# A change to a kernel

A Trainium2 kernel in raw Bass. Each change is traced through the code before it is run; then its result is given, and at the end why.

## The inputs

From the reference program:

~~~python
D_MODEL = 2048
BATCH = 1
SEQ = 512
DEPTH = 2
GRID_W = 64
CTX_LEN = 256
HEAD_DIM = 128
HALF_DIM = HEAD_DIM // 2
AXIS_FREQS = HEAD_DIM // 4
ROPE_THETA = 10000.0
N_HEADS_A = 8
N_KV_A = 2
N_HEADS_B = 8
N_KV_B = 2
G_A = N_HEADS_A // N_KV_A
G_B = N_HEADS_B // N_KV_B
Q_BLOCK = 128
WINDOW = 128
BAND = Q_BLOCK + 2 * WINDOW
ATTN_SCALE = HEAD_DIM ** -0.5
NEG_INF = -1e30
Q_W = (N_HEADS_A + N_HEADS_B) * HEAD_DIM
KV_A_W = N_KV_A * HEAD_DIM
KV_B_W = N_KV_B * HEAD_DIM
KV_W = 2 * KV_A_W + 2 * KV_B_W
ATTN_WIDTH = Q_W
EVEN_IN = Q_W + KV_W + ATTN_WIDTH
POOL_WIDTH = D_MODEL
POOL_SIZES = (2, 4, 8, 16)
N_POOL_GROUPS = len(POOL_SIZES)
POOL_GROUP = POOL_WIDTH // N_POOL_GROUPS
ODD_IN = 2 * POOL_WIDTH
EPS = 1e-6
N_EVEN = (DEPTH + 1) // 2
N_ODD = DEPTH // 2
DEPTH_2 = 1
SB_HEADS = D_MODEL // (2 * HEAD_DIM)
RET_HEADS = D_MODEL // (2 * HEAD_DIM)
SB_WIDTH = SB_HEADS * HEAD_DIM
RET_WIDTH = RET_HEADS * HEAD_DIM
MIX_WIDTH = SB_WIDTH + RET_WIDTH
RET_CHUNK = 128
def setup_inputs(seed=0):
    out = dict(first_inputs(seed))
    for name, value in second_inputs(seed + 1).items():
        if name != "x":
            out[name + "_2"] = value
    return out
def setup_inputs(seed=0):
    import zlib
    import numpy as np
    out = dict(_drawn_inputs(seed))
    spreads = {}
    factors = {'ev_pre_g': 2.772,
     'ev_post_g': 3.002,
     'ev_q_norm': 8.0,
     'ev_k_norm': 8.0,
     'ev_sink': 8.0,
     'od_post_g': 3.659,
     'norm_gain_2': 4.48,
     'sb_q_gain_2': 8.0,
     'sb_k_gain_2': 8.0,
     'ret_norm_gain_2': 8.0}
    for name, (base, spread) in spreads.items():
        noise = np.random.default_rng([zlib.crc32(name.encode()), seed]).standard_normal(out[name].shape)
        drawn = base * np.exp(spread * noise) if base else spread * noise
        out[name] = __import__('jax').numpy.asarray(drawn.astype(out[name].dtype))
    for name, factor in factors.items():
        out[name] = (out[name] * factor).astype(out[name].dtype)
    return out
~~~

## The kernel

This version passes the check below. Parts that the changes do not touch are left out, as marked.

~~~python
from contextlib import ExitStack
import concourse.bass as bass
from concourse import mybir
F32 = mybir.dt.float32
F32R = mybir.dt.float32r
ALU = mybir.AluOpType
ACT = mybir.ActivationFunctionType
AX_X = mybir.AxisListType.X
P = 128
D = 2048
KT = 16
SEQ = 512
CTX = 256
EPS = 1e-6
SCALE = 128.0 ** -0.5
NAT_LOG_EXP = 6
INPUTS = [
    "x", "c", "ctx", "c_ctx", "ev_mod_w", "ev_mod_b", "ev_pre_g", "ev_post_g", "ev_w_in", "ev_q_norm",
    "ev_k_norm", "ev_sink", "ev_w_out", "od_mod_w", "od_mod_b", "od_pre_g", "od_post_g", "od_w_in",
    "od_pool_w", "od_pool_scale", "od_w_out", "c_2", "w_ada_2", "b_ada_2", "norm_gain_2", "w_in_2",
    "sb_q_gain_2", "sb_k_gain_2", "ret_norm_gain_2", "w_out_2",
]
SMALL = [[("c", 0, 16), ("c_ctx", 16, 16), ("c_2", 32, 16), ("ev_pre_g", 48, 16), ("ev_post_g", 64, 16),
# ... lines 24 to 27 left out
TABLES = ["t_sq", "t_mask", "t_sb", "t_r4", "t_rope_a", "t_rope_b", "t_rcnt", "t_decay"]
class Sig:
    def __init__(self, sem):
        self.sem, self.n, self.value = sem, 0, {}
    def up(self, *keys, by=1):
        self.n += by
        for k in keys:
            self.value[k] = self.n
        return self.sem, by
class Count:
    def then_inc(self, sem, by):
        return self
    def matmul(self, *a, **k):
        return self
# ... lines 42 to 44 left out
    def __init__(self, eng, real):
        self.o, self.real, self.past = eng, real, {}
    def wait_ge(self, sig, key):
        if self.real:
            v = sig.value[key]
            if v > self.past.get(sig.sem.name, 0):
                self.o.wait_ge(sig.sem, v)
                self.past[sig.sem.name] = v
def program(nc, T, out):
    with ExitStack() as ctx:
        build(nc, ctx, T, out)
def build(nc, ctx, T, out):
    base = nc.sbuf_base
    end = nc.sbuf_usable_end
    arena = ctx.enter_context(nc.sbuf_tensor("arena", [P, (end - base) // 4 - 64], F32))
    del arena
    top = [(base + 63) // 64 * 64]
    def place(name, shape, dt, at=None):
        size = 4
        for s in shape[1:]:
            size *= s
        if at is None:
            at = top[0]
            top[0] += (size + 31) // 32 * 32
            assert top[0] <= end - 32, (name, top[0], end)
        return nc.alloc_sbuf_tensor_at(name, list(shape), dt, offset=at), at
    HHI, h0 = place("HHI", [P, KT, SEQ], F32R)
    HLO, _ = place("HLO", [P, KT, SEQ], F32R)
    Y, y0 = place("Y", [P, KT, SEQ], F32)
    CT, _ = place("CT", [P, KT, CTX], F32, y0)
    CLO, _ = place("CLO", [P, KT, CTX], F32R, y0)
    CHI, _ = place("CHI", [P, KT, CTX], F32R, y0 + 4 * KT * CTX)
    XN = [place(f"XN{i}", [P, D], F32, h0 + 4 * i * D)[0] for i in range(6)]
    LATE = [place(f"LATE{i}", [P, 4, 256], F32, h0 + 4 * SEQ * (KT + 8 + 2 * i))[0] for i in range(4)]
    NR, NS = 3, 3
    RAW = [place(f"RAW{i}", [P, 4, 256], F32)[0] for i in range(NR)]
    WHI = [place(f"WHI{i}", [P, 4, 256], F32R)[0] for i in range(NS)]
    WLO = [place(f"WLO{i}", [P, 4, 256], F32R)[0] for i in range(NS)]
    MRAW = [place(f"MRAW{i}", [P, 4, 256], F32)[0] for i in range(2)]
    MACC = [place(f"MACC{i}", [P, 256], F32)[0] for i in range(2)]
    d0 = top[0]
    SQ2 = [place(f"SQ{i}", [P, SEQ], F32)[0] for i in range(2)]
    TM, _ = place("TM", [P, SEQ], F32)
    TY, _ = place("TY", [P, SEQ], F32)
    TT_, _ = place("TT", [P, SEQ], F32)
    DUMP, _ = place("DUMP", [P, D], F32, d0)
    RB, _ = place("RB", [P, 6, P], F32, d0 - 2048)
    IDN, _ = place("IDN", [P, P], F32)
    ONE, _ = place("ONE", [P, P], F32)
    CS, _ = place("CS", [P, SEQ], F32)
    SN, _ = place("SN", [P, SEQ], F32)
    MK, _ = place("MK", [P, 3, P], F32)
    COL, _ = place("COL", [P, 304], F32)
    MOD, _ = place("MOD", [P, 3, 48], F32)
    MODX, _ = place("MODX", [P, 32], F32)
    SC, _ = place("SC", [P, 48], F32)
    SM, _ = place("SM", [P, 64], F32)
    s0 = top[0]
    room = end - 32 - s0
    def scratch(name, shape, dt, off):
        size = 4
        for s in shape[1:]:
            size *= s
        assert off + size <= room, (name, off, size, room)
        return place(name, shape, dt, s0 + off)[0]
    K1 = 1024
    PR = scratch("PR", [P, 3, P], F32, 46 * K1 - 1536)
    KTA = scratch("KTA", [P, 4, 768], F32, 0)
    VV = scratch("VV", [P, 6, 512], F32, 12 * K1)
    PB = [scratch(f"PB{i}", [P, 768], F32, 24 * K1 + i * 3 * K1) for i in range(2)]
    PT = scratch("PT", [P, 6, SEQ], F32, 30 * K1)
    QR = scratch("QR", [P, 2, SEQ], F32, 42 * K1)
    MORE = [scratch(f"MORE{i}", [P, 4, 256], F32, 32 * K1 + i * 4 * K1) for i in range(2)]
    ROW = [scratch(f"ROW{i}", [P, 256], F32, 40 * K1 + i * K1) for i in range(2)]
    RS = scratch("RS", [P, 32], F32, 44 * K1)
    SC32 = scratch("SC32", [P, KT, 32], F32, 42 * K1)
    YSQ = [scratch(f"YSQ{i}", [P, SEQ], F32, 32 * K1 + i * 2 * K1) for i in range(2)]
    XY = [scratch(f"XY{i}", [P, SEQ], F32, 36 * K1 + i * 2 * K1) for i in range(2)]
    SUMS = [scratch(f"SUM{i}", [P, SEQ], F32, 40 * K1 + i * 2 * K1) for i in range(3)]
    XR = scratch("XR", [P, KT, SEQ], F32, 0)
    UP = [scratch(f"UP{i}", [P, 4, 544], F32, i * 8704) for i in range(3)]
    PHI = scratch("PHI", [P, 4, SEQ], F32R, 26112)
    PLO = scratch("PLO", [P, 4, SEQ], F32R, 26112 + 8192)
    RC = scratch("RC", [P, SEQ], F32, 26112 + 16384)
# ... lines 129 to 131 left out
    SPH = scratch("SPH", [P, 1280], F32R, 24 * K1)
    SPL = scratch("SPL", [P, 1280], F32R, 29 * K1)
    DK = scratch("DK", [P, SEQ], F32, 24 * K1)
    LS = scratch("LS", [P, SEQ], F32, 34 * K1)
    LSB = scratch("LSB", [P, SEQ], F32, 36 * K1)
    WB = [scratch(f"WB{i}", [P, SEQ], F32, 38 * K1 + i * 2 * K1) for i in range(2)]
    TA = [scratch(f"TA{i}", [P, SEQ], F32, 42 * K1 + i * 2 * K1) for i in range(2)]
    TRIR = scratch("TRIR", [P, P], F32R, 46 * K1)
    ONER = scratch("ONER", [P, P], F32R, 46 * K1 + 512)
    XO = [scratch(f"XO{i}", [P, SEQ], F32, 32 * K1 + i * 2 * K1) for i in range(4)]
    LS2 = [LS, LSB]
    SQ4 = SQ2 + [TM, TT_]
    ROOT1, ROOT2, NORM2 = COL[:, 12:16], COL[:, 32:36], COL[:, 36:40]
    OFF = {3: 0, 2: 128, 1: 384, 0: 768}
    def bank(name, n=512):
        return ctx.enter_context(nc.psum_tensor(name, [P, n], F32))
    G = [[bank("G0"), bank("G1")], [bank("G2"), bank("G3")]]
    S = bank("S", 1024)
    TB = bank("TB")
    OB = bank("OB")
    def sig(name):
        return Sig(ctx.enter_context(nc.semaphore("s_" + name)))
    raw = [sig(f"raw{i}") for i in range(NR)]
    mraw = [sig(f"mraw{i}") for i in range(8)]
    par, sel, cst, rope, tri, spill, rcd, dkd = map(sig, ("par", "sel", "cst", "rope", "tri", "spill", "rc", "dk"))
    xnd = [sig(f"xn{i}") for i in range(6)]
# ... lines 158 to 160 left out
    def on_chip(*names):
        made = [sig(n) for n in names]
        sigs.extend(made)
        return made
    p_col, p_xt, p_stat, p_row, p_cols, p_gemm, p_red, p_score, p_turn, p_pv = on_chip(
        "p_col", "p_xt", "p_stat", "p_row", "p_cols", "p_gemm", "p_red", "p_score", "p_turn", "p_pv")
    p_z, p_cum, p_sv, p_out = on_chip("p_z", "p_cum", "p_sv", "p_out")
    a_intro, a_whi, a_xt, a_sq, a_rs, a_row, a_h, a_ev, a_exp, a_turn, a_silu, a_sqy = on_chip(
        "a_intro", "a_whi", "a_xt", "a_sq", "a_rs", "a_row", "a_h", "a_ev", "a_exp", "a_turn", "a_silu", "a_sqy")
    a_ph, a_st, a_out, a_sum = on_chip("a_ph", "a_st", "a_out", "a_sum")
    v_intro, v_wlo, v_xt, v_rs, v_xn, v_cols, v_h, v_acc, v_msum, v_mod, v_nr, v_sm, v_gate, v_silu = on_chip(
        "v_intro", "v_wlo", "v_xt", "v_rs", "v_xn", "v_cols", "v_h", "v_acc", "v_msum", "v_mod", "v_nr", "v_sm", "v_gate",
        "v_silu")
# ... lines 174 to 176 left out
    XS = nc.dram_tensor("x_spill", [P, KT, SEQ], F32)
    MUL, ADD, SUB, MAX, MIN = ALU.mult, ALU.add, ALU.subtract, ALU.max, ALU.min
    def f(t):
        return t.bitcast(F32)
    def weight(w, n0, nk=KT, k0=0):
        return [w[(k0 + c) * P:(k0 + c + 4) * P, n0:n0 + 256].rearrange("(t p) n -> p t n", p=P)
                for c in range(0, nk, 4)]
    def out_units(w):
        a, b = weight(w, 0), weight(w, 256)
        return [a[:3] + b[:3] + a[3:] + b[3:]] + [weight(w, 256 * i) for i in range(2, 8)]
    def pool_units(g):
        return [weight(T["od_pool_w"][0, g], 0, 4), weight(T["od_pool_w"][0, g], 256, 4)]
    ev_w, od_w, w2 = T["ev_w_in"][0], T["od_w_in"][0], T["w_in_2"][0]
    def both(w, n0, n1):
        return [c for two in zip(weight(w, n0), weight(w, n1)) for c in two]
# ... lines 192 to 230 left out
    TWO = [(0, 0), (0, 4), (0, 8), (1, 0), (1, 4), (1, 8), (0, 12), (1, 12)]
    def added_by_pool(k):
        return k > 3
    def x_done(layer, k):
        return (g_ux, (layer, k)) if added_by_pool(k) else (v_ux, (layer, k, 2))
    def banded(h):
        return h >= 8
    def kv_of(h):
        return h // 4 if h < 8 else 2 + (h - 8) // 4
    def score_jobs(h, qt):
        if not banded(h):
            return 0, [(j, j * P) for j in range(6)]
        t0, t1 = max(0, qt - 1), min(3, qt + 1)
        n = t1 - t0 + 1
        lo = 512 - n * P
        return lo, [(t0 + j, lo + j * P) for j in range(n)] + [(4, 512), (5, 640)]
    def pooled_in(g):
        return 2 if g % 2 == 0 else 1
    def make_plan():
# ... lines 250 to 256 left out
        def put(*stage):
            todo.append(stage)
        def load_next():
            if at["load"] < len(chunks):
                put("load", at["load"])
                at["load"] += 1
        def split_next():
            put("split", at["split"])
            at["split"] += 1
            load_next()
        def step(gens):
            for g in list(gens):
                if next(g, False) is False and g in background:
                    background.remove(g)
        def finish(g):
            if g in background:
                for _ in g:
                    pass
                background.remove(g)
        def gated(pair):
            while gates[pair]:
                finish(gates[pair].pop())
# ... lines 279 to 294 left out
        def gemm(kind, layer, quiet=False):
            pair = at["pair"] % 2
            gated(pair)
            def work(u, i, c, last):
                for nt in range(2):
                    for jj in range(2):
                        put("mm", kind, layer, u, i, c, nt, jj, pair, last)
                        step(background)
            return unit(work, quiet), pair
# ... lines 304 to 327 left out
            def work(u, i, c, last):
                uu, k0 = TWO[c]
                pair = (first + uu) % 2
                if c == 3:
                    gated(pair)
                if c == 6:
                    tail()
                for nt in range(2):
                    for jj in range(2):
                        put("mm2", "y", layer, u, i, uu, k0, nt, jj, pair)
                        step(background)
            return unit(work), first
        def gemm_tok(layer, tiles, pair):
            def work(u, i, c, last):
                for t in range(tiles):
                    put("mt", layer, u, i, c, t, pair, last, t == tiles - 1)
                    step(background)
            return unit(work)
# ... lines 346 to 363 left out
        def reduce_pending():
            while pending:
                t = pending.pop()
                put("mod_sum", t)
                summed.add(t)
        def need_mods(t):
            while t not in summed:
                next(mods)
# ... lines 372 to 412 left out
        def pieces(i):
            keys = [[(k, "k", nt) for nt in range(2)] for k in (2 * i, 2 * i + 1)]
            values = [[(k, "v", t) for t in range(3)] for k in (2 * i, 2 * i + 1)]
            if i == 7:
                return keys[0] + keys[1] + values[0] + values[1]
            return keys[0] + values[0] + keys[1] + values[1]
        def kv_piece(k, what, part):
            put("kv", k, what, part)
            if k % 4 == 3 and part == (1 if what == "k" else 2):
                split_next()
        prologue()
        def norm_rope(key, stat):
            if stat:
                put("nr_square", key)
                yield
                yield
                put("nr_stat", key)
                yield
            else:
                yield
            put("nr_apply", key)
            yield
        def chain(gens):
            for g in gens:
                for _ in g:
                    yield
        for nt in range(2):
# ... lines 440 to 445 left out
        u, pair = gemm("hc", 1)
        finish(task)
        for nt in range(2):
# ... lines 449 to 451 left out
        pair = at["pair"] % 2
# ... lines 453 to 456 left out
        def silu_pair(layer, k0, pair, u):
            for nt in range(2):
                put("silu_a", layer, k0 + nt, pair, nt, u)
                yield
                yield
                put("silu_b", layer, k0 + nt, pair, nt, u)
                if nt == 0:
                    yield
                    yield
        def silu(*args):
            g = silu_pair(*args)
            gates[args[2]].append(g)
            background.append(g)
        def pair_task(p):
            for i in range(2):
                for _ in norm_rope(("q", 2 * p + i), p < 4):
                    yield
            yield
            events = {}
            def later(t, *stage):
                events.setdefault(t, []).append(stage)
            for n in range(8):
                later(3 * n, "rows", n)
            t = 0
            while events:
                for what, *a in reversed(events.pop(t, [])):
                    if what == "rows":
                        i, qt = divmod(a[0], 4)
                        h, n = 2 * p + i, 8 * p + a[0]
                        scored.append(n)
                        put("score", h, qt)
                        reduce_pending()
                        put("softmax", h, qt, n)
                        two = len(score_jobs(h, qt)[1]) > 4
                        late = 1 if a[0] % 4 == 0 else 0
                        later(t + 4 + late, "turn", h, qt, n, 0, not two)
                        if two:
                            later(t + 5 + late, "turn", h, qt, n, 1, True)
                        if qt == 3:
                            later(t + 7, "pv", h)
                    elif what == "pv":
                        put("pv", *a)
                        later(t + 1, "gate", *a)
                    else:
                        put(what, *a)
                t += 1
                yield
# ... lines 504 to 517 left out
            def tail():
                for g in list(background):
                    finish(g)
                for k in range(12, KT):
                    put("y_split", layer, k, h_unit)
                for q in range(4):
                    put("x_back", layer, q)
# ... lines 525 to 545 left out
        def products(layer, tiles, apart):
            for k in tiles:
                for _ in range(apart):
                    yield
                put("o_more", layer, k)
                if k == 13:
                    for _ in range(7):
                        yield
                    put("o_sums", layer)
# ... lines 555 to 557 left out
            def tiles():
                for k in range(0, KT, 2):
                    for j in ((0, 1), (2, 3, 4, 5))[k // 2] if k < 4 else (k + 2, k + 3):
                        if j < KT:
                            put("x_add", layer - 1, j)
                    if k % 4 == 2:
                        put("x_keep", layer, k // 4)
                    put("tile", layer, k, h_unit)
                    if k > 2:
                        yield
                        yield
            return gemm_dual(layer, tiles())
        def write_out(q):
            for i in range(4):
                put("x_out", q, i)
                yield
# ... lines 574 to 595 left out
        def pool_product(g):
            mix_last[g] = at["unit"] + 1
            for uu in range(2):
                u, pair = gemm("p", g)
                for nt in range(2):
                    gated(0)
                    gated(1)
                    put("mix_gate", g, 2 * uu + nt, pair, nt, u)
# ... lines 604 to 631 left out
        def timed(events):
            t = 0
            while events:
                for stage in events.pop(t, []):
                    put(*stage)
                t += 1
                yield
# ... lines 639 to 712 left out
        for _ in write_out(3):
# ... lines 714 to 716 left out
    plan = make_plan()
    def rows_of(key):
        what, n = key
        if what == "k":
            return KTA[:, n, 0:SEQ], SEQ, COL[:, 153:154]
        if what == "kc":
            return KTA[:, n, SEQ:768], CTX, COL[:, 153:154]
        if what == "q":
            return QR[:, n % 2, :], SEQ, COL[:, 152:153]
        if what == "q3":
            return Q2[n // 2 % 2][:, n % 2, :], SEQ, COL[:, 154:155]
        return K2[n // 2 % 2][:, n % 2, :], SEQ, COL[:, 155:156]
    def runs_of(part):
        runs = []
        for x, (j, c0) in enumerate(part):
            if runs and runs[-1][1] + runs[-1][2] == j:
                runs[-1][2] += 1
            else:
                runs.append([x, j, 1])
        return runs
    def operand(kind, layer, k):
        if kind == "p":
            return PHI[:, k, :], PLO[:, k, :], (v_pool, (layer, "lo", 3))
        if kind == "y":
            return HHI[:, k, :], HLO[:, k, :], (v_ysp, (layer, k))
        return HHI[:, k, :], HLO[:, k, :], ((v_h, ("x", k)) if layer == 1 else (v_tile, (layer, k)))
    def z_bank(kt):
        return S[:, kt % 2 * 512 + kt * P:kt % 2 * 512 + 512]
    def level_of(g, level):
        lo, hi, cur, sh = 1, 544, 1, 1
        for _ in range(level):
            lo, hi, cur, sh = lo + sh, hi - sh, 3 - cur, 2 * sh
        return cur, 3 - cur, lo + sh, hi - sh, sh
    def sp_program(e):
        e.o.dma_start(PR[:, :, :], T["small"].rearrange("a p n -> p a n")).then_inc(*par.up("par", by=16))
        e.o.dma_start(IDN[:, :], T["t_sq"][0]).then_inc(*cst.up("idn", by=16))
        e.o.dma_start(ONE[:, :], T["t_sq"][1]).then_inc(*cst.up("cst", by=16))
        for n in range(6):
            src = T["ctx"][0, n * P:(n + 1) * P, :] if n < 2 else T["x"][0, (n - 2) * P:(n - 1) * P, :]
# ... lines 756 to 779 left out
        def add(o, a, b):
            return e.o.tensor_tensor(o, a, b, ADD)
        def scratch_free(layer):
            if layer == 1:
                e.wait_ge(p_pv, 15)
            elif layer == 2:
                e.wait_ge(p_gemm, ("mix", 3))
                e.wait_ge(v_pool, (3, "lo", 3))
            else:
                e.wait_ge(p_sv, (15, "end"))
                e.wait_ge(v_gate, (3, 15))
# ... lines 791 to 878 left out
    def act_program(e):
        sq = [None, None]
        chain = None
        ls = [None, None]
        cum = None
        def af(o, i, fn, bias=0.0, scale=1.0):
            return e.o.activation(o, i, fn, bias=bias, scale=scale)
        def cp(o, i, scale=1.0):
            return e.o.activation(o, i, ACT.Copy, scale=scale)
        def scratch_free(layer):
            if layer == 1:
                e.wait_ge(p_pv, 15)
            else:
                e.wait_ge(p_gemm, ("mix", 3))
                e.wait_ge(v_pool, (3, "lo", 3))
        def rstd(key, stat, n, bank, count):
            e.wait_ge(p_stat, stat)
            e.wait_ge(v_intro, "eps")
            if chain:
                e.wait_ge(*chain)
            af(TY[:, 0:n], bank, ACT.Ln, SM[:, 50:51], 1.0 / count).then_inc(*a_rs.up((key, 1)))
            e.wait_ge(a_rs, (key, 1))
            af(TY[:, 0:n], TY[:, 0:n], ACT.Exp, 0.0, -0.5).then_inc(*a_rs.up((key, 2)))
# ... lines 902 to 914 left out
        for stage, *a in plan:
# ... lines 916 to 929 left out
            elif stage == "x_rstd":
                e.wait_ge(a_sum, 5)
                e.wait_ge(v_intro, "eps")
                af(RS[:, 6:12], RS[:, 0:6], ACT.Ln, SM[:, 50:51], 1.0 / D).then_inc(*a_rs.up(("in", 1)))
                e.wait_ge(a_rs, ("in", 1))
                af(RS[:, 6:12], RS[:, 6:12], ACT.Exp, 0.0, -0.5).then_inc(*a_rs.up(("in", 2)))
            elif stage == "x_cast":
                e.wait_ge(p_xt, "cast")
                cp(TT_[:, 0:CTX], OB[:, 0:CTX]).then_inc(*a_xt.up("cast"))
            elif stage == "row_copy":
                n, = a
                e.wait_ge(p_row, 4 * n + 3)
                if n >= 2:
                    e.wait_ge(p_cols, n - 2)
                cp(ROW[n % 2][:, :], S[:, 512:768]).then_inc(*a_row.up(n))
            elif stage == "h_pair":
                i, = a
                for k in (2 * i, 2 * i + 1):
                    e.wait_ge(v_h, ("x", k, "full"))
                    e.wait_ge(p_xt, (5, 3))
                    e.o.activation(HHI[:, k, :], SQ2[k % 2][:, :], ACT.Identity,
                                   bias=MOD[:, 0, k:k + 1]).then_inc(*a_h.up(("x", k)))
                for k in (2 * i, 2 * i + 1):
                    e.wait_ge(v_h, ("c", k, "full"))
                    e.o.activation(CHI[:, k, :], TM[:, k % 2 * CTX:k % 2 * CTX + CTX], ACT.Identity,
                                   bias=MODX[:, k:k + 1]).then_inc(*a_h.up(("c", k)))
                    sq[k % 2] = v_h, ("x", k)
                chain = v_h, ("x", 15, "full")
            elif stage == "split":
                i, = a
                e.wait_ge(raw[i % NR], i)
                if i >= NS:
                    e.wait_ge(p_gemm, i - NS)
                cp(WHI[i % NS][:, :, :], RAW[i % NR][:, :, :]).then_inc(*a_whi.up(i))
            elif stage == "k_copy":
                side, nt, pair, u = a
# ... lines 966 to 968 left out
                e.wait_ge(spill, 1)
                cp(KTA[:, kh, 0:SEQ], G[pair][nt][:, :]).then_inc(*a_ev.up(("k", kh)))
                cp(KTA[:, kh, SEQ:768], OB[:, nt * CTX:(nt + 1) * CTX]).then_inc(*a_ev.up(("kc", kh)))
            elif stage == "v_copy":
                side, i, pair, u = a
                e.wait_ge(p_gemm, (u, 1) if side else (u, "v"))
                bank = G[pair][i] if i < 2 else OB if side else S
                cp(VV[:, 2 * i:2 * i + 2, side * 256:side * 256 + 256],
                   bank[:, 0:512].rearrange("p (t n) -> p t n", t=2)).then_inc(*a_ev.up(("v", side, i)))
            elif stage == "nr_square":
                key, = a
                t, n, _ = rows_of(key)
                e.wait_ge(a_ev, key)
                e.wait_ge(*sq[1])
                af(SQ2[1][:, 0:n], t, ACT.Square).then_inc(*a_sq.up(key))
                sq[1] = p_stat, key
            elif stage == "nr_stat":
                key, = a
                n = rows_of(key)[1]
                rstd(key, key, n, TB[:, 0:n], 128)
            elif stage == "nr_apply":
                chain = v_nr, (a[0], "end")
            elif stage == "q_copy":
                p, nt, pair, u = a
                h = 2 * p + nt
                e.wait_ge(p_gemm, (u, nt))
                if p:
                    e.wait_ge(p_score, (h - 2, 3))
                else:
                    e.wait_ge(p_gemm, (2, 1))
                cp(QR[:, nt, :], G[pair][nt][:, :], SCALE if p >= 4 else 1.0).then_inc(*a_ev.up(("q", h)))
            elif stage == "softmax":
                h, qt, n = a
                lo, jobs = score_jobs(h, qt)
                i = 24 + 4 * (n % 4)
                nm = SM[:, i:i + 1]
                e.wait_ge(v_sm, (h, qt, "max"))
                if n >= 2:
                    e.wait_ge(p_turn, n - 2)
                else:
                    e.wait_ge(p_gemm, (2, 1))
                e.o.activation(PB[n % 2][:, lo:768], S[:, lo:768], ACT.Exp, bias=nm, scale=1.0,
                               accum_out=SM[:, i + 1:i + 2]).then_inc(*a_exp.up((h, qt)))
                if banded(h):
                    e.wait_ge(a_exp, (h, qt))
                    af(SM[:, i + 2:i + 3], SM[:, 8 + h:9 + h], ACT.Exp, nm).then_inc(*a_exp.up((h, qt, "sink")))
            elif stage == "turn":
                h, qt, n, part, final = a
                bank = OB if part else TB
                e.wait_ge(p_turn, (h, qt, part))
                if h:
                    e.wait_ge(p_pv, h - 1)
                runs = runs_of(score_jobs(h, qt)[1][4 * part:4 * part + 4])
                for x, j, m in runs:
# ... lines 1023 to 1025 left out
            elif stage == "silu_a":
# ... lines 1027 to 1029 left out
                if sq[0]:
                    e.wait_ge(*sq[0])
                af(t, G[pair][nt][:, :], ACT.Abs).then_inc(*a_silu.up((layer, k, 1)))
                e.wait_ge(a_silu, (layer, k, 1))
                af(t, t, ACT.Exp, 0.0, -1.0).then_inc(*a_silu.up((layer, k, 2)))
                e.wait_ge(a_silu, (layer, k, 2))
                af(t, t, ACT.Ln, 1.0).then_inc(*a_silu.up((layer, k, 3)))
                sq[0] = v_silu, (layer, k)
            elif stage == "silu_b":
                layer, k, pair, nt, u = a
                e.wait_ge(v_silu, (layer, k, "log"))
                af(SQ2[0][:, :], SQ2[0][:, :], ACT.Exp).then_inc(*a_silu.up((layer, k, 4)))
            elif stage == "y_split":
                layer, k, hu = a
                e.wait_ge(v_gate, (layer, k))
                e.wait_ge(p_gemm, (hu, 1))
                cp(HHI[:, k, :], Y[:, k, :]).then_inc(*a_h.up(("y", layer, k)))
            elif stage == "o_copy":
                layer, k, pair, nt, u, done = a
                if layer < 3:
# ... lines 1050 to 1052 left out
                    elif k == 1:
                        e.wait_ge(*sq[1])
                    elif k == 4:
                        e.wait_ge(*sq[0])
                    elif k == 0:
                        scratch_free(layer)
                    else:
                        e.wait_ge(v_ysp, (layer, 15))
                    t = SQ4[k % 4] if k else SUMS[0]
                    af(t[:, :], G[pair][nt][:, :], ACT.Square).then_inc(*a_sqy.up((layer, k)))
                    if k and k % 4 < 2:
                        sq[k % 4] = g_sum, (layer, k)
                    e.wait_ge(v_ysp, (layer, 15))
                    e.wait_ge(v_intro, ("gate", layer))
                    cp(Y[:, k, :], G[pair][nt][:, :], MOD[:, layer - 1, 32 + k:33 + k]).then_inc(
                        *a_ev.up(("o", layer, k)))
            elif stage == "o_more":
                layer, k = a
                e.wait_ge(a_ev, ("o", layer, k))
                if k > 2:
                    e.wait_ge(v_xy, (layer, k - 2, "yy"))
# ... lines 1074 to 1185 left out
    def dve_program(e):
        sq = [None, None]
        turned = None
        def tt(o, a, b, op):
            return e.o.tensor_tensor(o, a, b, op)
        def ts(o, a, s1, s2, op0, op1=None):
            return e.o.tensor_scalar(o, a, s1, s2, op0, op1) if op1 else e.o.tensor_scalar(o, a, s1, None, op0)
        def stt(o, a, s, b, op0, op1):
            return e.o.scalar_tensor_tensor(out=o, in0=a, scalar=s, in1=b, op0=op0, op1=op1)
        def rstd(key, n, bank, count):
            t, y = TT_[:, 0:n], TY[:, 0:n]
            e.wait_ge(a_rs, (key, 1))
            ts(TM[:, 0:n], bank, 1.0 / count, EPS, MUL, ADD).then_inc(*v_rs.up((key, 1)))
            e.wait_ge(a_rs, (key, 2))
            tt(t, y, y, MUL).then_inc(*v_rs.up((key, 2)))
            e.wait_ge(v_rs, (key, 2))
            stt(t, t, -0.5, TM[:, 0:n], MUL, MUL).then_inc(*v_rs.up((key, 3)))
            e.wait_ge(v_rs, (key, 3))
            stt(y, t, 1.5, y, ADD, MUL).then_inc(*v_rs.up((key, 4)))
# ... lines 1205 to 1218 left out
        for stage, *a in plan:
# ... lines 1220 to 1258 left out
            elif stage == "h_pair":
# ... lines 1260 to 1263 left out
                for k in (2 * i, 2 * i + 1):
                    if i:
                        e.wait_ge(v_h, ("x", k - 2))
                    stt(SQ2[k % 2][:, :], XR[:, k, :], MOD[:, 0, 16 + k:17 + k], TY[:, :], MUL, MUL).then_inc(
                        *v_h.up(("x", k, "full")))
                for k in (2 * i, 2 * i + 1):
# ... lines 1270 to 1273 left out
                for k in (2 * i, 2 * i + 1):
                    e.wait_ge(a_h, ("x", k))
                    if k >= 8:
                        e.wait_ge(p_row, last_in[4 + (k - 8) // 2])
                    stt(HLO[:, k, :], SQ2[k % 2][:, :], MOD[:, 0, k:k + 1], f(HHI[:, k, :]), ADD, SUB).then_inc(
                        *v_h.up(("x", k)))
                    sq[k % 2] = v_h, ("x", k)
# ... lines 1281 to 1288 left out
            elif stage == "mod_acc":
# ... lines 1290 to 1294 left out
                for j in range(4):
                    col = SC[:, c0 + 4 * c + j:c0 + 4 * c + j + 1]
                    if c == 0 and j == 0:
                        if t >= 2:
                            e.wait_ge(p_red, t - 2)
                        ts(acc[:, :], r[:, j, :], col, None, MUL).then_inc(*v_acc.up((n, j)))
                    else:
                        e.wait_ge(v_acc, (n, j - 1) if j else (n - 1, 3))
                        stt(acc[:, :], r[:, j, :], col, acc[:, :], MUL, ADD).then_inc(*v_acc.up((n, j), n))
            elif stage == "mod_sum":
                t, = a
# ... lines 1306 to 1310 left out
                e.wait_ge(v_msum, t)
                tt(m, m, COL[:, bias + 2 * nb:bias + 2 * nb + 2], ADD).then_inc(*v_mod.up(t))
            elif stage == "nr_square":
                sq[1] = p_stat, a[0]
# ... lines 1315 to 1318 left out
            elif stage == "nr_apply":
                key, = a
                what, h = key
                t, n, gain = rows_of(key)
                cur = t
                e.wait_ge(a_ev, key)
                if what in ("q3", "k3"):
                    e.wait_ge(v_rs, (key, 4))
                    if what == "q3":
                        e.wait_ge(v_intro, "q3_scale")
                    stt(t, t, gain, TY[:, :], MUL, MUL).then_inc(*v_nr.up((key, "end")))
                    continue
                if what == "kc" or what == "k" and h < 2 or what == "q" and h < 8:
                    e.wait_ge(v_rs, (key, 4))
                    if what == "q":
                        e.wait_ge(v_intro, "q_scale")
                    cur = TM[:, 0:n]
                    stt(cur, t, gain, TY[:, 0:n], MUL, MUL).then_inc(*v_nr.up((key, "normed")))
                    e.wait_ge(v_nr, (key, "normed"))
                if what == "kc":
                    e.o.tensor_copy(t, cur).then_inc(*v_nr.up((key, "end")))
                else:
                    e.wait_ge(rope, "a")
                    if turned:
                        e.wait_ge(*turned)
                    tt(TT_[64:P, 0:n], cur[0:64, :], SN[0:64, 0:n], MUL).then_inc(*v_nr.up((key, 1)))
                    tt(TT_[0:64, 0:n], cur[64:P, :], SN[64:P, 0:n], MUL).then_inc(*v_nr.up((key, "cross")))
                    e.wait_ge(v_nr, (key, "cross"))
                    tt(t, cur, CS[:, 0:n], MUL).then_inc(*v_nr.up((key, 3)))
                    e.wait_ge(v_nr, (key, 3))
                    tt(t, t, TT_[:, 0:n], ADD).then_inc(*v_nr.up((key, "end")))
                turned = v_nr, (key, "end")
            elif stage == "q_scale":
                e.wait_ge(v_intro, "col")
                ts(COL[:, 152:153], COL[:, 152:153], SCALE, None, MUL).then_inc(*v_intro.up("q_scale"))
            elif stage == "score":
                h, qt = a
                lo, jobs = score_jobs(h, qt)
                if banded(h):
                    e.wait_ge(p_score, (h, qt))
                    e.wait_ge(tri, "mask")
                    if qt > 0:
                        tt(S[:, lo:lo + P], S[:, lo:lo + P], MK[:, 0, :], ADD).then_inc(*v_sm.up((h, qt, "mask")))
                    if qt < 3:
                        tt(S[:, 384:512], S[:, 384:512], MK[:, 1, :], ADD).then_inc(*v_sm.up((h, qt, "mask")))
            elif stage == "softmax":
                h, qt, n = a
                lo, jobs = score_jobs(h, qt)
                i = 24 + 4 * (n % 4)
                nm, rs = SM[:, i:i + 1], SM[:, i + 1:i + 2]
                if banded(h):
                    e.wait_ge(v_sm, (h, qt, "mask"))
                else:
                    e.wait_ge(p_score, (h, qt))
                e.o.tensor_reduce(nm, S[:, lo:768], AX_X, MAX, negate=True).then_inc(
                    *v_sm.up((h, qt, "row"), (h, qt, "max")))
                if banded(h):
                    e.wait_ge(v_sm, (h, qt, "row"))
                    ts(nm, nm, SM[:, h:h + 1], None, MIN).then_inc(*v_sm.up((h, qt, "max")))
                    e.wait_ge(a_exp, (h, qt, "sink"))
                    tt(rs, rs, SM[:, i + 2:i + 3], ADD).then_inc(*v_sm.up((h, qt, "total")))
                    e.wait_ge(v_sm, (h, qt, "total"))
                e.wait_ge(a_exp, (h, qt))
                e.o.reciprocal(rs, rs).then_inc(*v_sm.up((h, qt, "inverse")))
                e.wait_ge(v_sm, (h, qt, "inverse"))
                ts(PB[n % 2][:, lo:768], PB[n % 2][:, lo:768], rs, None, MUL).then_inc(*v_sm.up((h, qt, "p")))
            elif stage == "gate":
                h, = a
                e.wait_ge(p_pv, h)
                e.wait_ge(v_silu, (1, h))
                tt(Y[:, h, :], OB[:, :], Y[:, h, :], MUL).then_inc(*v_gate.up((1, h)))
            elif stage == "silu_a":
                layer, k, pair, nt, u = a
                t = SQ2[0][:, :]
                e.wait_ge(a_silu, (layer, k, 3))
                stt(t, G[pair][nt][:, :], 0.0, t, MIN, SUB).then_inc(*v_silu.up((layer, k, "log")))
                sq[0] = v_silu, (layer, k)
            elif stage == "silu_b":
# ... lines 1397 to 1404 left out
                if layer == 2:
                    stt(Y[:, k, :], z, COL[:, 128 + k:129 + k], t, MUL, MUL).then_inc(*v_silu.up((layer, k)))
                else:
                    tt(Y[:, k, :], z, t, MUL).then_inc(*v_silu.up((layer, k)))
            elif stage == "gate_gain":
                layer, = a
                e.wait_ge(v_mod, (7, 31)[layer - 1])
                g = MOD[:, layer - 1, 32:48]
                tt(g, g, COL[:, 32 + 32 * layer:48 + 32 * layer], MUL).then_inc(*v_intro.up(("gate", layer)))
            elif stage == "y_split":
                layer, k, hu = a
                e.wait_ge(a_h, ("y", layer, k))
                tt(HLO[:, k, :], Y[:, k, :], f(HHI[:, k, :]), SUB).then_inc(*v_ysp.up((layer, k)))
            elif stage == "o_copy":
                layer, k, pair, nt, u, done = a
                if layer == 3:
# ... lines 1421 to 1423 left out
                    e.wait_ge(back[k // 4], 3)
                    stt(Y[:, k, :], G[pair][nt][:, :], MOD[:, 2, 32 + k:33 + k], XR[:, k, :], MUL, ADD).then_inc(
                        *v_res.up(k))
                elif k and k % 4 < 2:
                    sq[k % 4] = g_sum, (layer, k)
            elif stage == "o_more":
                layer, k = a
                e.wait_ge(a_ev, ("o", layer, k))
                e.wait_ge(back[k // 4], layer)
                if k > 2:
# ... lines 1434 to 1629 left out
    def pe_program(e):
        tb, ob = (v_intro, "sink"), None
        gf = [[None, None], [None, None]]
        sf = [None, None]
        def mm(o, l, r, start, stop):
            return e.o.matmul(o, l, r, start=start, stop=stop, skip_group_check=True)
        def tr(o, i):
            return e.o.transpose(o, i, IDN[:, :])
        def token_sums(x, tile, start):
            for n in range(4):
                o = OB[:, n:n + 1] if x == 0 else S[:, 512 + 4 * x + n:513 + 4 * x + n]
                t = mm(o, tile[:, n * P:(n + 1) * P], ONE[:, 0:1], start and n == 0, True)
            return t
        def split_mm(o, wh, wl, hi, lo, start, stop):
            mm(o, wh, hi, start, False)
            mm(o, wh, lo, False, False)
            return mm(o, wl, hi, False, stop)
# ... lines 1647 to 1652 left out
        for stage, *a in plan:
# ... lines 1654 to 1753 left out
            elif stage == "mm2":
# ... lines 1755 to 1758 left out
                for j in (2 * jj, 2 * jj + 1):
# ... lines 1760 to 1762 left out
                    if k == 0:
                        e.wait_ge(*gf[pair][nt])
                    t = split_mm(G[pair][nt][:, :], wh[:, j, cols], wl[:, j, cols], hi, lo, k == 0, k == 15)
                    if k == 15 or nt and j == 3:
                        t.then_inc(*p_gemm.up(*([i] if nt and j == 3 else []),
                                              *([(u, "two", uu, nt)] if k == 15 else [])))
            elif stage == "mt":
# ... lines 1770 to 1774 left out
                for j in range(4):
# ... lines 1776 to 1786 left out
                    if begin:
                        e.wait_ge(*(gf[pair][t_ // 2] if t_ < 4 else ob))
                    mm(o, hi, wh[:, j, :], begin, False)
                    mm(o, lo, wh[:, j, :], False, False)
# ... lines 1791 to 1805 left out
            elif stage == "mod_sum":
                t, = a
                acc = MACC[t % 2]
                e.wait_ge(v_acc, 4 * t + 3)
                e.wait_ge(*tb)
                tr(TB[:, 0:P], acc[:, 0:P])
                tr(TB[:, P:2 * P], acc[:, P:2 * P]).then_inc(*p_red.up(t))
                tb = v_msum, t
            elif stage == "nr_stat":
                key, = a
                n = rows_of(key)[1]
                e.wait_ge(a_sq, key)
                e.wait_ge(*tb)
                mm(TB[:, 0:n], ONE[:, :], SQ2[1][:, 0:n], True, True).then_inc(*p_stat.up(key))
                tb = v_rs, (key, 1)
            elif stage == "q_copy":
                p, nt, pair, u = a
                gf[pair][nt] = a_ev, ("q", 2 * p + nt)
            elif stage == "score":
                h, qt = a
                lo, jobs = score_jobs(h, qt)
                kt = KTA[:, kv_of(h), :]
                lq = QR[:, h % 2, qt * P:(qt + 1) * P]
                e.wait_ge(*sf[0])
                e.wait_ge(*sf[1])
                e.wait_ge(v_nr, (("k", 3), "end"))
                e.wait_ge(v_nr, (("q", h), "end"))
                t0 = max(0, qt - 1) * P if banded(h) else 0
                mm(S[:, lo:512], lq, kt[:, t0:t0 + 512 - lo], True, True)
                mm(S[:, 512:768], lq, kt[:, 512:768], True, True).then_inc(*p_score.up((h, qt)))
                sf = [(a_exp, (h, qt))] * 2
            elif stage == "turn":
                h, qt, n, part, final = a
                bank = OB if part else TB
                jobs = score_jobs(h, qt)[1][4 * part:4 * part + 4]
                e.wait_ge(v_sm, (h, qt, "p"))
                e.wait_ge(*(ob if part else tb))
                for x, (j, c0) in enumerate(jobs):
                    t = tr(bank[:, x * P:(x + 1) * P], PB[n % 2][:, c0:c0 + P])
# ... lines 1845 to 1849 left out
            elif stage == "pv":
                h, = a
                col = slice(kv_of(h) * P, kv_of(h) * P + P)
                e.wait_ge(a_ev, ("v", 1, 2))
                e.wait_ge(*tb)
                e.wait_ge(*ob)
                for n, j in enumerate([4, 5, 0, 1, 2, 3]):
# ... lines 1857 to 1864 left out
            elif stage == "o_copy":
                layer, k, pair, nt, u, done = a
                gf[pair][nt] = (a_ev, ("o", layer, k)) if layer < 3 else (v_res, k)
                if layer < 3 and k >= 14:
                    e.wait_ge(a_sqy, (layer, k))
                    token_sums(0, SQ4[k % 4], False).then_inc(*p_stat.up(("o", layer, k)))
            elif stage == "o_sums":
                layer, = a
# ... lines 1873 to 1878 left out
            elif stage == "o_more":
                layer, k = a
                if k >= 14:
                    e.wait_ge(v_xy, (layer, k))
                    token_sums(1, XY[k % 2], False)
                    e.wait_ge(a_sq, ("e", layer, k))
                    token_sums(2, YSQ[k % 2], False).then_inc(*p_stat.up(*([("m", layer + 1)] if k == 15 else [])))
            elif stage == "o_rstd":
                layer, = a
                e.wait_ge(v_rs, (("o", layer), 4))
                e.wait_ge(*tb)
                for n in range(4):
                    t = tr(TB[:, n * P:(n + 1) * P], ROOT1[:, n:n + 1].to_broadcast([P, P]))
# ... lines 1892 to 1981 left out
        def _(eng):
            sp_program(Lane(eng, True))
        @block.gpsimd
        def _(eng):
            pool_program(Lane(eng, True))
        @block.scalar
        def _(eng):
            act_program(Lane(eng, True))
        @block.vector
        def _(eng):
            dve_program(Lane(eng, True))
        @block.tensor
        def _(eng):
            pe_program(Lane(eng, True))
# ... lines 1996 to 1999 left out
    sq = np.stack([np.eye(P), np.ones((P, P))]).astype(f4)
# ... lines 2001 to 2006 left out
    def rope(ang):
        c, s = np.cos(ang).T, np.sin(ang).T
        return np.stack([np.concatenate([c, c]), np.concatenate([s, -s])]).astype(f4)
# ... lines 2010 to 2022 left out
def kernel(**inputs):
# ... lines 2024 to 2035 left out
    for name in [n for n in INPUTS if n not in packed] + TABLES + ["small"]:
        a = np.ascontiguousarray(const[name] if name in const else inputs[name])
        arrays[f"in_{name}"] = a
        T[name] = nc.dram_tensor(f"in_{name}", a.shape, F32, kind="ExternalInput").ap()
    out = nc.dram_tensor("out_x", (1, SEQ, D), F32, kind="ExternalOutput").ap()
# ... lines 2041 to 2044 left out
~~~

## The check

Each version is built for the chip and then run in the instruction-level simulator with its race detector on. The run must end, and the outputs must be finite and agree with the reference within bounds. A version can fail by a data race, a semaphore race, a deadlock, NaN or inf, wrong values, a read of memory that it has not written, or a refusal by the build. The simulator fills memory that was never written with NaN and refuses most reads of bytes that still belong to an earlier tile. The race detector takes semaphore waits and drains, with what follows from them, as order. Queue order serves between TensorE's matmuls and transposes, except in the row-tile case below; on another engine it does not order a compute instruction's write after an earlier compute instruction's read, whatever the distance. It also counts as data races, when nothing orders them, two engines on one PSUM bank and 32-partition quadrant, reads included; two matmuls from different row tiles of one tiling mode into one bank and quadrant; and two Pool instructions in which different Q7 cores both read or both write the same 16 partitions, the cores being counted from each operand's start partition. A wait on an engine's compute instruction covers its earlier compute instructions. Most reads of SBUF or PSUM bytes last written under another tensor's name are refused, padding included.

## Change 1, to the kernel above

~~~diff
--- before.py
+++ after.py
@@ -142,6 +142,8 @@
     LS2 = [LS, LSB]
     SQ4 = SQ2 + [TM, TT_]
     ROOT1, ROOT2, NORM2 = COL[:, 12:16], COL[:, 32:36], COL[:, 36:40]
+    QMEAN, QTEMP, QROOT = COL[:, 0:8], COL[:, 8:16], COL[:, 16:24]
+    QSQ = [SQ2[1], TM]
     OFF = {3: 0, 2: 128, 1: 384, 0: 768}
     def bank(name, n=512):
         return ctx.enter_context(nc.psum_tensor(name, [P, n], F32))
@@ -468,9 +470,16 @@
             gates[args[2]].append(g)
             background.append(g)
         def pair_task(p):
-            for i in range(2):
-                for _ in norm_rope(("q", 2 * p + i), p < 4):
-                    yield
+            yield
+            put("nr_apply", ("q", 2 * p))
+            yield
+            if p < 4:
+                put("q_stat", p)
+            yield
+            put("nr_apply", ("q", 2 * p + 1))
+            yield
+            if p < 4:
+                put("q_root", p)
             yield
             events = {}
             def later(t, *stage):
@@ -726,6 +735,8 @@
         if what == "q3":
             return Q2[n // 2 % 2][:, n % 2, :], SEQ, COL[:, 154:155]
         return K2[n // 2 % 2][:, n % 2, :], SEQ, COL[:, 155:156]
+    def q_root_of(h, qt):
+        return QROOT[:, h % 2 * 4 + qt:h % 2 * 4 + qt + 1]
     def runs_of(part):
         runs = []
         for x, (j, c0) in enumerate(part):
@@ -996,7 +1007,21 @@
                     e.wait_ge(p_score, (h - 2, 3))
                 else:
                     e.wait_ge(p_gemm, (2, 1))
-                cp(QR[:, nt, :], G[pair][nt][:, :], SCALE if p >= 4 else 1.0).then_inc(*a_ev.up(("q", h)))
+                if p >= 4:
+                    cp(QR[:, nt, :], G[pair][nt][:, :], SCALE).then_inc(*a_ev.up(("q", h)))
+                else:
+                    e.wait_ge(v_intro, "q_scale")
+                    cp(QR[:, nt, :], G[pair][nt][:, :], COL[:, 152:153]).then_inc(*a_ev.up(("q", h)))
+                    e.wait_ge(*chain)
+                    e.wait_ge(*(sq[1] if p == 0 else (p_stat, ("q", p - 1))))
+                    af(QSQ[nt][:, :], G[pair][nt][:, :], ACT.Square).then_inc(*a_sq.up(("q", h)))
+                    sq[1] = p_stat, ("q", p)
+            elif stage == "q_stat":
+                p, = a
+                e.wait_ge(v_rs, (("q", p), 1))
+                af(QROOT, QMEAN, ACT.Ln).then_inc(*a_rs.up((("q", p), 1)))
+                e.wait_ge(a_rs, (("q", p), 1))
+                af(QROOT, QROOT, ACT.Exp, 0.0, -0.5).then_inc(*a_rs.up((("q", p), 2)))
             elif stage == "softmax":
                 h, qt, n = a
                 lo, jobs = score_jobs(h, qt)
@@ -1007,7 +1032,8 @@
                     e.wait_ge(p_turn, n - 2)
                 else:
                     e.wait_ge(p_gemm, (2, 1))
-                e.o.activation(PB[n % 2][:, lo:768], S[:, lo:768], ACT.Exp, bias=nm, scale=1.0,
+                e.o.activation(PB[n % 2][:, lo:768], S[:, lo:768], ACT.Exp, bias=nm,
+                               scale=1.0 if banded(h) else q_root_of(h, qt),
                                accum_out=SM[:, i + 1:i + 2]).then_inc(*a_exp.up((h, qt)))
                 if banded(h):
                     e.wait_ge(a_exp, (h, qt))
@@ -1328,10 +1354,8 @@
                         e.wait_ge(v_intro, "q3_scale")
                     stt(t, t, gain, TY[:, :], MUL, MUL).then_inc(*v_nr.up((key, "end")))
                     continue
-                if what == "kc" or what == "k" and h < 2 or what == "q" and h < 8:
+                if what == "kc" or what == "k" and h < 2:
                     e.wait_ge(v_rs, (key, 4))
-                    if what == "q":
-                        e.wait_ge(v_intro, "q_scale")
                     cur = TM[:, 0:n]
                     stt(cur, t, gain, TY[:, 0:n], MUL, MUL).then_inc(*v_nr.up((key, "normed")))
                     e.wait_ge(v_nr, (key, "normed"))
@@ -1348,6 +1372,19 @@
                     e.wait_ge(v_nr, (key, 3))
                     tt(t, t, TT_[:, 0:n], ADD).then_inc(*v_nr.up((key, "end")))
                 turned = v_nr, (key, "end")
+            elif stage == "q_stat":
+                p, = a
+                e.wait_ge(p_stat, ("q", p))
+                ts(QMEAN, TB[:, 0:8], 1.0 / 128, EPS, MUL, ADD).then_inc(*v_rs.up((("q", p), 1)))
+                sq[1] = p_stat, ("q", p)
+            elif stage == "q_root":
+                p, = a
+                e.wait_ge(a_rs, (("q", p), 2))
+                tt(QTEMP, QROOT, QROOT, MUL).then_inc(*v_rs.up((("q", p), 2)))
+                e.wait_ge(v_rs, (("q", p), 2))
+                stt(QTEMP, QTEMP, -0.5, QMEAN, MUL, MUL).then_inc(*v_rs.up((("q", p), 3)))
+                e.wait_ge(v_rs, (("q", p), 3))
+                stt(QROOT, QTEMP, 1.5, QROOT, ADD, MUL).then_inc(*v_rs.up((("q", p), 4)))
             elif stage == "q_scale":
                 e.wait_ge(v_intro, "col")
                 ts(COL[:, 152:153], COL[:, 152:153], SCALE, None, MUL).then_inc(*v_intro.up("q_scale"))
@@ -1371,9 +1408,12 @@
                 else:
                     e.wait_ge(p_score, (h, qt))
                 e.o.tensor_reduce(nm, S[:, lo:768], AX_X, MAX, negate=True).then_inc(
-                    *v_sm.up((h, qt, "row"), (h, qt, "max")))
-                if banded(h):
-                    e.wait_ge(v_sm, (h, qt, "row"))
+                    *v_sm.up((h, qt, "row")))
+                e.wait_ge(v_sm, (h, qt, "row"))
+                if not banded(h):
+                    e.wait_ge(v_rs, (("q", h // 2), 4))
+                    ts(nm, nm, q_root_of(h, qt), None, MUL).then_inc(*v_sm.up((h, qt, "max")))
+                else:
                     ts(nm, nm, SM[:, h:h + 1], None, MIN).then_inc(*v_sm.up((h, qt, "max")))
                     e.wait_ge(a_exp, (h, qt, "sink"))
                     tt(rs, rs, SM[:, i + 2:i + 3], ADD).then_inc(*v_sm.up((h, qt, "total")))
@@ -1820,7 +1860,16 @@
                 tb = v_rs, (key, 1)
             elif stage == "q_copy":
                 p, nt, pair, u = a
-                gf[pair][nt] = a_ev, ("q", 2 * p + nt)
+                gf[pair][nt] = (a_ev if p >= 4 else a_sq), ("q", 2 * p + nt)
+            elif stage == "q_stat":
+                p, = a
+                e.wait_ge(*tb)
+                for nt in range(2):
+                    e.wait_ge(a_sq, ("q", 2 * p + nt))
+                    for n in range(4):
+                        t = mm(TB[:, 4 * nt + n:4 * nt + n + 1], QSQ[nt][:, n * P:(n + 1) * P], ONE[:, 0:1], True, True)
+                t.then_inc(*p_stat.up(("q", p)))
+                tb = v_rs, (("q", p), 1)
             elif stage == "score":
                 h, qt = a
                 lo, jobs = score_jobs(h, qt)
~~~

### Trace

1. Hunks in order.
 - New names: QMEAN, QTEMP, QROOT = COL columns 0:8, 8:16, 16:24; QSQ = [SQ2[1], TM].
 - pair_task: `norm_rope` is replaced by nr_apply, q_stat, nr_apply, q_root (the q_ stages for p < 4).
 - `q_root_of(h, qt)` picks QROOT column h%2*4+qt.
 - ACT q_copy: for p < 4 it scales by COL 152, squares G into QSQ[nt] and raises a_sq. ACT also gains q_stat (Ln, Exp).
 - ACT softmax: per-partition scale. DVE nr_apply: q is dropped from the normed branch.
 - DVE gains q_stat and q_root; softmax multiplies nm by the root.
 - PE: gf after q_copy becomes a_sq for p < 4, and q_stat puts eight one-column matmuls into TB[:, 0:8].

2. Arithmetic. Old: q · rstd · gain · SCALE, then rope, scores, exp(S − max). The rstd is per token, and tokens are the free columns of QR, so it commutes with rope (a per-token linear map). In S tokens are partitions, so the scale [P,1] on exp is the right axis. `nm` = −max, then times root > 0, gives −root·max. The matmul `mm(TB[:, 4 * nt + n...], QSQ[nt][:, n*P:(n+1)*P], ONE[:, 0:1])` gives the sum over 128 dims for each token of tile n, in column 4nt+n. QROOT column h%2*4+qt matches, since h = 2p+nt. The Newton step y(1.5 − 0.5·y²·m) is formed correctly.

3. PSUM bits. Eight matmuls with start=True share the TB bank. Each is its own group, and the PSUM page of the Trainium skill says first_mm clears bits and not data, so columns 0 to 6 keep their values. Closed.

4. COL columns 0:24. SMALL puts c at 0:16 and c_ctx at 16:32. The printed reader takes activated values from SC, so the raw columns look free once SC exists. The filling lines of SC are left out. ROOT1 (12:16) belongs to o_rstd, after attention. Nothing printed shows a clash.

5. DVE nr_apply for q, h < 8. The removed waits are v_rs (key,4), q_scale and v_nr (key, "normed"), the last together with its `stt`; q_scale moved to ACT before the copy. Now cur = t = QR. TT_ is written after `turned`, and `tt(t, cur, CS...)` comes after the wait on "cross", which covers both cross reads. This is the path heads 8 to 15 use. Order holds.

6. Does PE release G too early? gf becomes a_sq ("q", 2p+nt), raised by the Square, which is the later reader of G[pair][nt] on ACT; a wait on it covers the copy before it. Closed.

7. TB in q_stat. PE waits `*tb`, then sets `tb = v_rs, (("q", p), 1)`, raised by the DVE read of TB[:, 0:8]. Later turns wait on it. Closed.

8. ACT waits in q_copy, p = 0, nt = 0. Lines: `e.wait_ge(*chain)`, where chain is v_nr of the last nr_apply in the plan, an earlier stage. Then `e.wait_ge(*(sq[1] if p == 0 else (p_stat, ("q", p - 1))))`: sq[1] is the pair left by the last nr_square, (p_stat, a k or kc key), already produced by an earlier nr_stat. The Square raises a_sq ("q",0). Then `sq[1] = p_stat, ("q", p)` runs, so sq[1] = (p_stat, ("q", 0)).

9. p = 0, nt = 1. Question: what does the conditional select now? p is still 0, so it takes sq[1], which step 8 has just overwritten with (p_stat, ("q", 0)). The assignment is inside the p < 4 branch and runs for every nt. So ACT emits a wait for p_stat ("q", 0) before the Square that raises a_sq ("q", 1).

10. Who raises p_stat ("q", 0)? Only PE's q_stat for p = 0: `t.then_inc(*p_stat.up(("q", p)))` after the nt loop. Inside that loop, at nt = 1, stands `e.wait_ge(a_sq, ("q", 2 * p + nt))` = a_sq ("q", 1). ACT waits for p_stat ("q",0); PE waits for a_sq ("q",1) before raising it. That is a cycle.

11. Can something open the cycle? Lane.wait_ge skips a wait only if the value is not above `past`. p_stat ("q",0) is a fresh count above every earlier p_stat value ACT has waited for, so the wait is emitted. All printed p_stat increments are PE's, in plan order, so a later one cannot supply the count while PE is stuck. The printed stages that reset ACT's sq[1] are h_pair, nr_square and o_copy; the plan lines that put q_copy are left out, but an nr_square between the two halves would be odd. The nt order does not matter, as either first half overwrites sq[1]. The dry pass fills sig.value for the key, so the forward reference raises no Python error and becomes a real wait.

12. For p = 1 to 3 the explicit (p_stat, ("q", p − 1)) is used for both nt, and q_stat of p − 1 needs only squares of p − 1, so there is no cycle. The fault is limited to p = 0, but every run passes there.

13. DVE and softmax, briefly. DVE q_root waits a_rs, and softmax waits v_rs (("q", h // 2), 4) before using the root. ACT's exp waits v_sm max, which follows that root on DVE. These close.

14. Weighing. Data flow and arithmetic hold where printed. The one fault met is the ACT/PE cycle of steps 9 and 10, certain on every schedule once pair 0 is reached. No race is seen before it. Forecast: the run stops in a deadlock, ACT waiting on p_stat and PE on a_sq.

Verdict before the run: it deadlocks (chance of passing: 4 in 100).

### Result

The version deadlocked.

~~~text
DeadlockException: Deadlock detected!
simulate(): machine quiescent with 40 timeline(s) still parked — deadlock:
  core 0 I-12883: parked on SemWait { wait: SyncWait { sync_type: semaphore, id: 150, ant_name: Some("s_a_sq"), wait_mode: sem_ge_imm, wait_value: Some(6), wait_reg: None }, receive_overhead_ns: 29 }
  core 0 I-1489: parked on SemWait { wait: SyncWait { sync_type: semaphore, id: 142, ant_name: Some("s_p_pv"), wait_mode: sem_ge_imm, wait_value: Some(16), wait_reg: None }, receive_overhead_ns: 8 }
  core 0 I-2036: parked on SemWait { wait: SyncWait { sync_type: semaphore, id: 135, ant_name: Some("s_p_stat"), wait_mode: sem_ge_imm, wait_value: Some(5), wait_reg: None }, receive_overhead_ns: 8 }
[cut]
~~~

## Trying a fix

Steps 9 and 10 found it: PE is parked on `s_a_sq` 6, the square of ("q", 1); ACT is parked on `s_p_stat` 5, that is ("q", 0). The `s_p_pv` 16 waiter likely only follows. The list is cut.

~~~diff
--- before.py
+++ after.py
@@ -1016,5 +1016,4 @@
                     e.wait_ge(*(sq[1] if p == 0 else (p_stat, ("q", p - 1))))
                     af(QSQ[nt][:, :], G[pair][nt][:, :], ACT.Square).then_inc(*a_sq.up(("q", h)))
-                    sq[1] = p_stat, ("q", p)
             elif stage == "q_stat":
                 p, = a
@@ -1023,4 +1022,5 @@
                 e.wait_ge(a_rs, (("q", p), 1))
                 af(QROOT, QROOT, ACT.Exp, 0.0, -0.5).then_inc(*a_rs.up((("q", p), 2)))
+                sq[1] = p_stat, ("q", p)
             elif stage == "softmax":
                 h, qt, n = a
~~~

Both squares of pair 0 now wait for the older reader in `sq[1]`, so PE can get both and raise ("q", 0). Setting `sq[1]` in `q_stat` still guards the later square in SQ2[1], as DVE does. No count or space changes. The deadlock may have hidden a clash over COL 0:24 or TM in left-out lines, such as `silu_b`, or a value error; the printed waits on QROOT and QMEAN hold. Chance of passing: 80 in 100.

The patched version passed the check.

The run confirms that moving the assignment to `q_stat` ends the deadlock and that nothing the check looks for was hidden behind it; the patched version was not run on a chip. The patch cures the fault. It gives up no overlap and no part of the change. The line added in `q_stat`, kept for the later wait on `sq[1]` in `o_copy`, was not tested alone. The forecast's worry about `silu_b` rested on left-out lines.

## Why change 1 failed

The rule comes from the code: a semaphore wait whose only increment lies behind that same wait never ends. Before the change each key had its own square and its own statistic: `nr_stat` in PE waited for one `a_sq` key, and `sq[1]` named that key only for the next square. The change lets one statistic cover two squares.

A chip would hang too (not run): the hang page of the Trainium skill lists unsatisfiable semaphore waits as a cause.

The trace in hindsight. Steps 8 to 10 decided it, and they hold. The result settles step 11's doubt about an `nr_square` between the two halves of `q_copy`: nothing reset `sq[1]`, since the cycle formed. Step 4 (COL columns 0:24 free once SC is filled) rested partly on left-out lines. The patched version keeps those columns and passes, so no reported race or wrong value stands against step 4.

To carry over. When a handler that runs once per half records a completion key in a tracking variable, evaluate that variable again for the second half. Check that the key it now names is not raised only after that half's own work.
